# A change to a kernel

A Trainium2 kernel in raw Bass. Each change is traced through the code before it is run; then its result is given, and at the end why.

## The inputs

From the reference program:

~~~python
D_MODEL = 1024
BATCH = 1
SEQ = 512
DEPTH = 2
GRID_W = 64
CTX_LEN = 256
N_EVEN = (DEPTH + 1) // 2
N_ODD = DEPTH // 2
EPS = 1e-6
NEG_INF = -1e30
ROPE_THETA = 10000.0
BLOCK = 128
HG_WIDTH = D_MODEL // 2
HG_HEAD_DIM = 128
HG_HEADS = HG_WIDTH // HG_HEAD_DIM
HG_CHUNK = 64
SW_HEAD_DIM = 64
SW_Q_HEADS = (D_MODEL // 2) // SW_HEAD_DIM
SW_KV_HEADS = 2
WINDOW = 128
AB_CUTS = [HG_WIDTH, 2 * HG_WIDTH, 3 * HG_WIDTH, 4 * HG_WIDTH, 5 * HG_WIDTH,
           5 * HG_WIDTH + SW_Q_HEADS * SW_HEAD_DIM,
           5 * HG_WIDTH + (SW_Q_HEADS + SW_KV_HEADS) * SW_HEAD_DIM]
AB_IN = 5 * HG_WIDTH + (SW_Q_HEADS + 2 * SW_KV_HEADS) * SW_HEAD_DIM
AB_MIX = HG_WIDTH + SW_Q_HEADS * SW_HEAD_DIM
GA_HEAD_DIM = 128
GA_Q_HEADS = D_MODEL // GA_HEAD_DIM
GA_KV_HEADS = 2
GA_CUTS = [GA_Q_HEADS * GA_HEAD_DIM, (GA_Q_HEADS + GA_KV_HEADS) * GA_HEAD_DIM]
GA_IN = (GA_Q_HEADS + 2 * GA_KV_HEADS) * GA_HEAD_DIM
PEER_HEADS = 8
PEER_N_KEYS = 128
PEER_KEY_DIM = 256
def setup_inputs(seed: int = 0) -> dict:
    key = jax.random.key(seed)
    ks = jax.random.split(key, 24)
    d = D_MODEL
    return {
        'x': _normal(ks[0], (BATCH, SEQ, d), 1.0),
        'c': _normal(ks[1], (BATCH, d), 1.0),
        'ctx': _normal(ks[2], (BATCH, CTX_LEN, d), 1.0),
        'c_ctx': _normal(ks[3], (d,), 1.0),
        'ada_w': _normal(ks[4], (DEPTH, d, 6 * d), 0.5 * d ** -0.5),
        'ada_b': _normal(ks[5], (DEPTH, 6 * d), 0.01),
        'norm_mix_g': 1.0 + _normal(ks[6], (DEPTH, d), 0.05),
        'norm_ffn_g': 1.0 + _normal(ks[7], (DEPTH, d), 0.05),
        'ab_w_in': _normal(ks[8], (N_EVEN, d, AB_IN), d ** -0.5),
        'ab_w_out': _normal(ks[9], (N_EVEN, AB_MIX, d), AB_MIX ** -0.5),
        'hg_lb_logits': _normal(ks[10], (N_EVEN + 1, HG_WIDTH), 1.0),
        'hg_norm_g': 1.0 + _normal(ks[11], (N_EVEN, HG_HEAD_DIM), 0.05),
        'sw_sink': _normal(ks[12], (N_EVEN, SW_Q_HEADS), 0.5),
        'ga_w_in': _normal(ks[13], (N_ODD, d, GA_IN), d ** -0.5),
        'ga_w_out': _normal(ks[14], (N_ODD, GA_Q_HEADS * GA_HEAD_DIM, d), (GA_Q_HEADS * GA_HEAD_DIM) ** -0.5),
        'ga_q_norm_g': 1.0 + _normal(ks[15], (N_ODD, GA_HEAD_DIM), 0.05),
        'ga_k_norm_g': 1.0 + _normal(ks[16], (N_ODD, GA_HEAD_DIM), 0.05),
        'peer_w_q': _normal(ks[17], (DEPTH, d, PEER_HEADS * PEER_KEY_DIM), d ** -0.5),
        'peer_sub_keys': _normal(ks[18], (DEPTH, PEER_HEADS, 2, PEER_N_KEYS, PEER_HALF), PEER_HALF ** -0.5),
        'peer_u': _normal(ks[19], (DEPTH, PEER_N_EXPERTS, d), d ** -0.5),
        'peer_v': _normal(ks[20], (DEPTH, PEER_N_EXPERTS, d), 1.0),
        'final_norm_g': 1.0 + _normal(ks[21], (d,), 0.05),
    }
def setup_inputs(seed=0):
    import zlib
    import numpy as np
    out = dict(_drawn_inputs(seed))
    spreads = {}
    factors = {'sw_sink': 8.0, 'ga_q_norm_g': 8.0, 'ga_k_norm_g': 8.0}
    for name, (base, spread) in spreads.items():
        noise = np.random.default_rng([zlib.crc32(name.encode()), seed]).standard_normal(out[name].shape)
        drawn = base * np.exp(spread * noise) if base else spread * noise
        out[name] = jnp.asarray(drawn.astype(out[name].dtype))
    for name, factor in factors.items():
        out[name] = (out[name] * factor).astype(out[name].dtype)
    return out
~~~

## The kernel

This version passes the check below. Parts that the changes do not touch are left out, as marked.

~~~python
from contextlib import ExitStack
import numpy as np
import concourse.bass as bass
from concourse import mybir
P = 128
D = 1024
DC = D // P
NX, NCTX = 512, 256
T = NX + NCTX
NT = T // P
NTX = NX // P
EPS = 1e-6
# ... lines 13 to 23 left out
KEYS = 128
EXPERTS = KEYS * KEYS
PH = 8
TOPK = 16
PICKS = PH * TOPK
# ... lines 29 to 43 left out
class Core:
# ... lines 45 to 48 left out
    def opener(self, ctx, phase):
# ... lines 50 to 56 left out
        def sb(name, shape, dt=F32):
            return ctx.enter_context(nc.sbuf_tensor(f"{phase}_{name}", shape, dt))
        def ps(name, shape, dt=F32):
            return ctx.enter_context(nc.psum_tensor(f"{phase}_{name}", shape, dt))
# ... lines 61 to 71 left out
def wait_plain(engine, sem, value, passed):
    engine.wait_ge(sem, value)
    if not isinstance(value, int):
        engine.sem_inc(passed, 1)
# ... lines 76 to 81 left out
MOD_GROUPS = 6 * D // MOD_GC
MOD_FIRST = 2 * D // MOD_GC
MOD_EARLY = [(0, g) for g in range(MOD_FIRST)]
MOD_LATE = [(0, g) for g in range(MOD_FIRST, MOD_GROUPS)] + [(1, g) for g in range(MOD_GROUPS)]
def add_bias(core, layer, lo, hi, sums):
    bias = core.vecs[:, V_BIAS + 48 * layer + lo:V_BIAS + 48 * layer + hi]
    return core.nc.vector.tensor_tensor(core.modc[:, layer, :, lo:hi].rearrange("p k m -> p m k"),
                                        sums.rearrange("p (m k) -> p m k", k=2),
                                        bias.unsqueeze(2).to_broadcast([P, hi - lo, 2]), ALU.add)
def apply_gain(core, layer, part):
    gain = (V_GMIX if part == 1 else V_GFFN) + 8 * layer
    for kind in range(2):
        v = core.modc[:, layer, kind, part * 8:part * 8 + 8]
        last = core.nc.vector.scalar_tensor_tensor(out=v, in0=v, scalar=1.0, in1=core.vecs[:, gain:gain + 8],
                                                   op0=ALU.add, op1=ALU.mult)
    return last
class Modulation:
# ... lines 99 to 112 left out
    def load(self, sp):
        for n, (layer, g) in enumerate(self.groups):
# ... lines 115 to 117 left out
            src = self.core.dram["ada_w"][layer].rearrange("(c p) n -> p c n", p=P)
            sp.dma_start(self.w[:, n % self.RING], src[:, :, g * MOD_GC:(g + 1) * MOD_GC]).then_inc(
# ... lines 120 to 158 left out
def modulation(core):
    nc = core.nc
    with ExitStack() as ctx:
        sb, ps, sem = core.opener(ctx, "mod")
# ... lines 163 to 166 left out
        square = sb("square", [P, D])
# ... lines 168 to 187 left out
        def _(act):
            for i in range(NT):
                src = core.dram["x"][i * P:(i + 1) * P, :] if i < NTX else core.dram["ctx"][(i - NTX) * P:(i - NTX + 1) * P, :]
                act.dma_start(core.h[:, i, :], src).then_inc(s_x[i], 16)
# ... lines 192 to 196 left out
            for i in range(NT):
# ... lines 198 to 202 left out
                nc.scalar.activation(ssq[:, i:i + 1], ssq[:, i:i + 1], ACT.Sqrt, scale=1.0 / D,
                                     bias=core.eps[:]).then_inc(s_std, 1)
        @block.vector
        def _(dve):
# ... lines 207 to 211 left out
            nc.vector.tensor_tensor(core.pairs[:], core.ident[0:4, 0:2], core.ident[0:4, 2:4], ALU.add)
# ... lines 213 to 217 left out
            link(nc.vector.tensor_scalar(t2, t2, 1.0, None, ALU.add))
            link(nc.vector.reciprocal(t2, t2))
            link(nc.vector.tensor_tensor(silu[:].rearrange("p c k -> p (c k)"), t2, core.vecs[:, V_C:V_C + 16],
                                         ALU.mult))
# ... lines 222 to 224 left out
            link(nc.vector.tensor_tensor(lbw[:, 8:12], lbw[:, 0:4], lbw[:, 4:8], ALU.add))
            link(nc.vector.reciprocal(lbw[:, 8:12], lbw[:, 8:12]))
            link(nc.vector.tensor_tensor(core.lb[:, 0:4], lbw[:, 0:4], lbw[:, 8:12], ALU.mult))
            link(nc.vector.tensor_scalar(core.lb[:, 4:8], core.lb[:, 0:4], -1.0, 1.0, ALU.mult, ALU.add))
            count = len(MOD_EARLY)
            for n in range(count + 1):
# ... lines 231 to 235 left out
                if i >= 0:
                    dve.wait_ge(s_std, i + 1)
                    link(nc.vector.reciprocal(ssq[:, i:i + 1], ssq[:, i:i + 1]))
                    link(nc.vector.tensor_scalar(core.h[:, i, :], core.h[:, i, :], ssq[:, i:i + 1], None, ALU.mult))
# ... lines 240 to 242 left out
class LateModulation(Modulation):
    def __init__(self, core, sb, ps, sem):
        super().__init__(core, MOD_LATE, sb, ps, sem)
        self.rows = sb("modrows", [96, 2, P])
        self.s_modc, self.s_turned = sem("modc"), sem("turned")
        self.s_rows, self.s_out = sem("modrows_made"), sem("modrows_out")
    def store(self, sp):
        for layer in range(2):
            sp.wait_ge(self.s_rows, layer + 1)
            sp.dma_start(self.core.dram["modr"][layer].rearrange("k (r q) -> (k r) q", q=P),
                         self.rows[:, layer, :]).then_inc(self.s_out, 16)
# ... lines 254 to 265 left out
        for layer in range(2):
# ... lines 267 to 270 left out
    def move_rows(self, dve):
        dve.wait_ge(self.s_turned, 1)
        for layer in range(2):
            self.core.nc.vector.tensor_copy(self.rows[:, layer, :],
                                            self.bank[0:96, layer * P:(layer + 1) * P]).then_inc(self.s_rows, 1)
def project(core, layer, feat, featT, tokV, ntok_cols, q_tiles, sums=None):
# ... lines 277 to 290 left out
    with ExitStack() as ctx:
        sb, ps, sem = core.opener(ctx, f"proj{layer}")
# ... lines 293 to 298 left out
        if layer == 0:
            aT = tokV[:].rearrange("p i n -> p (i n)")[:, 0:2 * D].rearrange("p (a c t) -> p a c t", a=2, t=P)
        else:
            aT = sb("aT", [P, 2, DC, P])[:]
        xn = featT[:, feat - 3:feat, :].rearrange("p m t -> p (m t)")[:, 0:2 * D].rearrange("p (a d) -> p a d", a=2)
# ... lines 304 to 320 left out
        def evacuate(eng, i):
            kind = 0 if i < NTX else 1
            if i >= 2:
                eng.wait_ge(s_aL, i - 1)
            for g in groups(i):
                eng.wait_ge(s_tr, g + 1)
                for c2 in range(2):
                    c = 2 * (g % 4) + c2
                    last = nc.scalar.activation(aT[:, i % 2, c, :], pt[:, g % 4, c2 * P:(c2 + 1) * P],
                                                ACT.Identity, scale=core.modc[:, layer, kind, 8 + c:9 + c],
                                                bias=core.modc[:, layer, kind, c:c + 1])
# ... lines 332 to 340 left out
        def _(sp):
            values = wtd.rearrange("p (c n) -> p c n", c=DC)
            for n, m in enumerate(order):
                if n >= WR:
                    sp.wait_ge(s_wL, n - WR + 1)
                if m < feat:
                    src = wfd[m].rearrange("p (c n) -> p c n", c=DC)
                else:
                    src = values[:, :, (m - feat) * P:(m - feat + 1) * P]
                sp.dma_start(wf[:, n % WR], src).then_inc(s_wf[n % WR], 16)
# ... lines 351 to 364 left out
        def _(act):
            for i in range(NT):
# ... lines 367 to 374 left out
                nc.scalar.activation(rstd[:, i:i + 1], ssq[:, i:i + 1], ACT.Sqrt, scale=1.0 / D,
# ... lines 376 to 381 left out
            def move_unit(n):
                m = order[n]
                act.wait_ge(s_f, n + 1)
                src = pf[:, n % 2].rearrange("p a n -> p (a n)")[:, 0:width(m)]
# ... lines 386 to 392 left out
                nc.scalar.activation(dst, src, ACT.Copy).then_inc(s_fe[n % 2], 1)
# ... lines 394 to 410 left out
        def _(dve):
# ... lines 412 to 422 left out
            for i in range(NT):
# ... lines 424 to 433 left out
                nc.vector.tensor_scalar(xn[:, i % 2, :], h[:, i, :], rstd[:, i:i + 1], None,
                                        ALU.mult).then_inc(s_xn, 1)
# ... lines 436 to 446 left out
            def gate(m):
                e, r = work[:, 0, m % 2], work[:, 1, m % 2]
                dve.wait_ge(s_exp, m + 1)
                link(nc.vector.tensor_scalar(r, e, 1.0, None, ALU.add))
                link(nc.vector.reciprocal(r, r))
                if is_forget(m):
                    hd = (m - F_FF) % HG_HEADS
                    lb, omlb = core.lb[:, hd:hd + 1], core.lb[:, 4 + hd:5 + hd]
                    link(nc.vector.scalar_tensor_tensor(out=featT[:, m, :], in0=e, scalar=omlb, in1=r,
                                                        op0=ALU.mult, op1=ALU.mult))
                    nc.vector.tensor_scalar(r, r, omlb, lb, ALU.mult, ALU.add).then_inc(s_forget, 1)
                else:
                    link(nc.vector.tensor_tensor(featT[:, m, :], featT[:, m, :], r, ALU.mult))
            def running_sums(m):
                if m in forgets:
                    dve.wait_ge(s_logf, forgets.index(m) + 1)
                    for s in range(NT):
                        last = nc.vector.tensor_tensor_scan(sums[:, m - F_FF, s, 1:P + 1], core.ones[:],
                                                            work[:, 1, m % 2, s * P:(s + 1) * P], 0.0,
                                                            ALU.mult, ALU.add)
# ... lines 467 to 470 left out
            for n, m in enumerate(order):
                high_weights(n + 2)
                if m < GATED:
                    bound(m)
                    gate(m)
# ... lines 476 to 518 left out
def hgrn(core, featT, tokV, C):
# ... lines 520 to 526 left out
    with ExitStack() as ctx:
        sb, ps, sem = core.opener(ctx, "hgrn")
# ... lines 529 to 544 left out
        S = {n: sem(n) for n in names}
# ... lines 546 to 653 left out
        def _(dve):
# ... lines 655 to 666 left out
            def scale_ends(hd):
# ... lines 668 to 670 left out
                nc.vector.tensor_tensor(qe[:, hb], qe[:, hb], q, ALU.mult)
                nc.vector.tensor_tensor(ke[:], ke[:], featT[:, F_FF + hd:F_FB + hd + 1:HG_HEADS, :], ALU.mult).then_inc(S["kqe"], 1)
            def carry_states(hd):
                hb = hd % 2
                for b in range(NB):
# ... lines 676 to 679 left out
                    else:
                        dve.wait_ge(S["state"], hd * NB + b)
                        ins = nc.vector.scalar_tensor_tensor(
                            out=state[:, hb, r, n + 1, :], in0=state[:, hb, r, n, :],
                            scalar=decay[:, hb, r, ORDER[r][n]:ORDER[r][n] + 1],
                            in1=pKV[:, b % 4, :], op0=ALU.mult, op1=ALU.add)
                    ins.then_inc(S["state"], 1)
            def scale_levels(hd, u, levels):
                q = featT[:, F_Q + hd, u * UW:(u + 1) * UW]
                for l in levels:
# ... lines 690 to 692 left out
                    nc.vector.tensor_tensor(kq[:, u, 1, l, :], kq[:, u, 1, l, :], q, ALU.mult)
                    nc.vector.tensor_tensor(left, left, halves(keys(hd, FORWARD), u, m)[0], ALU.mult)
                    nc.vector.tensor_tensor(right, right, halves(keys(hd, BACKWARD), u, m)[1],
                                            ALU.mult).then_inc(S["kq"], 1)
            def mask_pairs(n):
# ... lines 698 to 700 left out
                nc.vector.tensor_tensor(pm[:, n % 2], pP[:, n % 2], mask[:], ALU.mult).then_inc(S["pm"], 1)
# ... lines 702 to 727 left out
            for hd in range(HG_HEADS):
# ... lines 729 to 731 left out
                link(nc.vector.scalar_tensor_tensor(out=o, in0=o, scalar=core.vecs[:, V_HGN:V_HGN + 1], in1=std,
                                                    op0=ALU.mult, op1=ALU.mult))
                link(nc.vector.tensor_tensor(o, o, featT[:, F_G + hd, :], ALU.mult))
# ... lines 735 to 807 left out
def attention(core, layer, featT, tokV):
# ... lines 809 to 815 left out
    NBLK = NT if windowed else NTX
    CTX_TILES = [4, 5]
    LATE_FROM = 2
    def key_tiles(b):
        if not windowed:
            return CTX_TILES + list(range(NTX))
        if b >= NTX:
            return CTX_TILES
        return CTX_TILES + [k for k in (b - 1, b, b + 1) if 0 <= k < NTX]
# ... lines 825 to 841 left out
    with ExitStack() as ctx:
        sb, ps, sem = core.opener(ctx, f"att{layer}")
# ... lines 844 to 867 left out
        S = {n: sem(n) for n in names}
# ... lines 869 to 872 left out
        def _(sp):
# ... lines 874 to 878 left out
            if windowed:
                late.load(sp)
                sp.dma_start(core.h[:, 0:NTX, :], core.dram["x"].rearrange("(i p) d -> p i d", p=P)).then_inc(S["ahead"], 16)
                sp.dma_start(core.h[:, NTX:NT, :], core.dram["ctx"].rearrange("(i p) d -> p i d", p=P)).then_inc(S["ahead"], 16)
# ... lines 883 to 888 left out
        def _(pool):
            pool.wait_ge(S["const"], 64)
            for n, m in enumerate(rot_tiles):
# ... lines 892 to 895 left out
                nc.gpsimd.tensor_tensor(xc[:, n % 2, :], featT[:, m, 0:NX], cos[:], ALU.mult).then_inc(S["cos"], 1)
# ... lines 897 to 956 left out
        def _(dve):
            link = linker(dve, S["link"])
            link(nc.vector.tensor_scalar(nsink[:], core.vecs[:, V_SINK:V_SINK + HEADS], -1.0, None, ALU.mult))
            dve.wait_ge(S["const"], 64)
            def normalise(n):
# ... lines 962 to 966 left out
                nc.vector.scalar_tensor_tensor(out=x, in0=x, scalar=core.vecs[:, gain:gain + 1],
                                               in1=inv[:, n, 0:w], op0=ALU.mult,
                                               op1=ALU.mult).then_inc(S["normed"], 1)
            def rotate(n):
                m = rot_tiles[n]
                dve.wait_ge(S["rot"], n + 1)
                link(nc.vector.tensor_tensor(xs[:, n % 2, :], pX[:, 512 * (n % 2):512 * (n % 2) + 512], sin[:], ALU.mult))
                dve.wait_ge(S["cos"], n + 1)
                nc.vector.tensor_tensor(featT[:, m, 0:NX], xs[:, n % 2, :], xc[:, n % 2, :],
                                        ALU.add).then_inc(S["ready"], 1)
# ... lines 977 to 987 left out
            def maxima(n):
# ... lines 989 to 992 left out
                if windowed:
                    ins = nc.vector.tensor_scalar(negmax[:, n % 16:n % 16 + 1], mx[:, n % 2:n % 2 + 1], -scale,
                                                  nsink[:, pos:pos + 1], ALU.mult, ALU.min)
                else:
                    ins = nc.vector.tensor_scalar(negmax[:, n % 16:n % 16 + 1], mx[:, n % 2:n % 2 + 1], -scale,
                                                  None, ALU.mult)
# ... lines 999 to 1006 left out
            def divide(b):
                dve.wait_ge(S["PV"], (b + 1) * HEADS)
                rs = rowsum[:, b % 2, :]
                if windowed:
                    dve.wait_ge(S["es"], (b + 1) * HEADS)
                    link(nc.vector.tensor_tensor(rs, rs, esink[:, b % 2, :], ALU.add))
# ... lines 1013 to 1015 left out
                nc.vector.tensor_tensor(otok[:].rearrange("p (h d) -> p h d", d=dh),
                                        pO[:].rearrange("p (h d) -> p h d", d=dh),
                                        rs.unsqueeze(2).to_broadcast([P, HEADS, dh]), ALU.mult).then_inc(S["norm"], 1)
# ... lines 1019 to 1036 left out
        def _(pe):
# ... lines 1038 to 1060 left out
            def scores(n):
# ... lines 1062 to 1066 left out
                for at, k, w in runs(keys):
                    masked = [(j, 0 if keys[j] == b - 1 else 1) for j in range(at, at + w)
                              if windowed and b < NTX and k < NTX and keys[j] != b]
# ... lines 1070 to 1079 left out
                if n >= 1:
                    pe.wait_ge(S["evA"], n)
                    if wide_before[n]:
                        pe.wait_ge(S["evB"], wide_before[n])
                if b > 1 or (b == 1 and jobs[n][1] > 0):
                    pe.wait_ge(S["OTe"], b if jobs[n][1] > 0 else b - 1)
                for j in range(len(key_tiles(b))):
                    last = nc.tensor.transpose(pX[:, j * P:(j + 1) * P], p[:, n % 2, j * P:(j + 1) * P], core.ident[:])
                last.then_inc(S["T"], 1)
            def values(n):
                b, pos = jobs[n]
                _, _, _, cols = head(pos)
                pe.wait_ge(S["evA"], n + 1)
                if wide[n]:
                    pe.wait_ge(S["evB"], wide_before[n + 1])
                if b > 0 and pos == 0:
                    pe.wait_ge(S["norm"], b)
                keys = key_tiles(b)
                for j, k in enumerate(keys):
                    last = nc.tensor.matmul(pO[:, pos * dh:(pos + 1) * dh], pT[:, n % 2, j * P:(j + 1) * P],
                                            tokV[:, k, cols], start=(j == 0), stop=(j == len(keys) - 1))
                last.then_inc(S["PV"], 1)
            def turn_block(b, n):
                pe.wait_ge(S["norm"], b + 1)
                pe.wait_ge(S["evA"], n)
                if wide_before[n]:
                    pe.wait_ge(S["evB"], wide_before[n])
                for j in range(HEADS * dh // P):
                    last = nc.tensor.transpose(pX[:, j * P:(j + 1) * P], otok[:, j * P:(j + 1) * P], core.ident[:])
                last.then_inc(S["OT"], 1)
            scores(0)
            scores(1)
            for n, (b, pos) in enumerate(jobs):
                turn_weights(n)
                if n + 2 < len(jobs):
                    scores(n + 2)
                values(n)
                if pos == 0 and b > 0:
                    turn_block(b - 1, n + 1)
                if windowed and 0 <= n - LATE_FROM < len(MOD_LATE):
                    late.multiply(pe, n - LATE_FROM)
                if windowed and 0 <= n - LATE_FROM - 1 < len(MOD_LATE):
                    late.turn(pe, n - LATE_FROM - 1)
                if windowed and n == LATE_FROM + len(MOD_LATE) + 1:
                    late.turn_rows(pe)
            turn_block(NBLK - 1, len(jobs))
def features(core, count):
    return core.ring[:, 0:count * T].rearrange("p (m t) -> p m t", t=T)
def out_weights(core, layer, f):
    if layer == 0:
        at = F_FB * T + f * D if f < 6 else F_Q * T + (f - 6) * D
    else:
        at = FEAT1 * T + f * D
    return core.ring[:, at:at + D]
def mix_gate(core, layer, kind):
    if layer == 0:
        at = (F_Q * T + 2 * D, F_SK * T)[kind]
    else:
        at = 8 * T
    return core.ring[:, at:at + D]
def peer(core, layer):
    nc = core.nc
    tiles = NT if layer == 0 else NTX
    GROUP = 2
    DIAGS = 4
    EARLY = 4
# ... lines 1146 to 1153 stand in the diff
        sb, ps, sem = core.opener(ctx, f"peer{layer}")
        h = core.h
        wq = sb("wq", [P, DC, 2 * PH * P])
        skT = sb("skT", [P, 2 * PH, KEYS])
        ring = core.ring[:].rearrange("p (r d) -> p r d", r=RING)
        f_cur = sb("f_cur", [P, D])
# ... lines 1160 to 1167 stand in the diff
        topi = sb("topi", [P, 2 * PH, TOPK], U32)
        topf = sb("topf", [P, 2 * PH, TOPK])
        best = sb("best", [P, PH, TOPK])
        besti = sb("besti", [P, PICKS], U32)
        low = sb("low", [P, PICKS], U32)
        lowf = sb("lowf", [P, PICKS])
        highf = sb("highf", [P, PICKS])
        pick1 = sb("pick1", [P, PICKS])
        idx_next = sb("idx_next", [P, PICKS], U32)
        idx_cur = sb("idx_cur", [P, PICKS], U32)
        gate_next = sb("gate_next", [P, PH, TOPK])
        gate_cur = sb("gate_cur", [P, PICKS])
        gsum = sb("gsum", [P, PH])
        dots = sb("dots", [P, PICKS])
        acts = sb("acts", [P, PICKS])
        std = sb("std", [P, 2])
        iota = sb("iota", [P, 32])
        acc = ps("acc", [P, D])
        acc2 = ps("acc2", [P, D])
        stage = ps("stage", [P, 4, 512])
        names = ("w", "iota", "rows", "gate", "ssq", "std", "fn", "tr", "fT", "q", "qT", "s", "sc", "rt", "gsub", "gexp",
                 "routed", "idxA", "idxB", "free", "dot", "gelu", "diag", "accfree", "cur", "h",
                 "passed_pool", "passed_dve", "mixgate", "mixed", "gated", "added", "group")
        S = {n: sem(n) for n in names}
        landed = [sem(f"landed{i}") for i in range(RING)]
        block = ctx.enter_context(nc.Block())
        modr = core.dram["modr"]
        NEG = -3.0e38
        @block.sync
        def _(sp):
            sp.dma_start(iota[:], core.dram["consts"][:, C_IOTA:C_IOTA + 32]).then_inc(S["iota"], 16)
            def modulation_rows(tile):
# ... lines 1200 to 1216 stand in the diff
            modulation_rows(0)
            sp.dma_start(skT[:], core.dram[f"skT{layer}"].rearrange("m d n -> d m n")).then_inc(S["w"], 16)
            src = core.dram[f"wq{layer}"].rearrange("(c p) n -> p c n", p=P)
            for c in range(DC):
                sp.dma_start(wq[:, c, :], src[:, c, :]).then_inc(S["w"], 16)
            for tile in range(tiles):
                if tile + 1 < tiles:
                    modulation_rows(tile + 1)
                gate_rows(tile)
        @block.gpsimd
        def _(pool):
            def copy_half(tile, half):
                lo = 64 * half
                wait_plain(pool, S["routed"], tile + 1, S["passed_pool"])
                nc.gpsimd.tensor_copy(idx_cur[:, lo:lo + 64], idx_next[:, lo:lo + 64]).then_inc(
                    S["idxB" if half else "idxA"], 1)
            def gathers(tile, last):
                for k in range(PICKS):
                    if k == 0:
                        wait_plain(pool, S["idxA"], tile + 1, S["passed_pool"])
                    if k == 16:
                        copy_half(tile, 1)
                    if k == 64:
                        wait_plain(pool, S["idxB"], tile + 1, S["passed_pool"])
                    if k == 112 and not last:
                        copy_half(tile + 1, 0)
                    wait_plain(pool, S["free"], tile * PICKS + (k + 1), S["passed_pool"])
                    nc.gpsimd.indirect_dma_start(
                        ring[:, k % RING, :], None, core.dram[f"uv{layer}"],
                        bass.IndirectOffsetOnAxis(ap=idx_cur[:, k:k + 1], axis=0)).then_inc(landed[k % RING], 16)
            copy_half(0, 0)
            with pool.Fori(0, tiles - 1) as tile:
                gathers(tile, False)
            gathers(tiles - 1, True)
        @block.scalar
        def _(act):
            def root(tile):
                act.wait_ge(S["ssq"], tile + 1)
                nc.scalar.activation(std[:, 1:2], std[:, 0:1], ACT.Sqrt, scale=1.0 / D,
                                     bias=core.eps[:]).then_inc(S["std"], 1)
            def move_f(tile):
                act.wait_ge(S["tr"], tile + 1)
                nc.scalar.activation(rows[:, 0, :], stage[:, 0:2].rearrange("p a n -> p (a n)"),
# ... lines 1260 to 1266 stand in the diff
                nc.scalar.activation(sc[:, 4 * j:4 * j + 4, :].rearrange("p m t -> p (m t)"), stage[:, j % 2, :],
                                     ACT.Copy).then_inc(S["sc"], 1)
            def gate_exp(tile):
                act.wait_ge(S["gsub"], tile + 1)
                nc.scalar.activation(gate_next[:], gate_next[:], ACT.Exp).then_inc(S["gexp"], 1)
            def experts(tile, route):
                for k in range(PICKS):
                    if route:
                        if k == 6:
                            root(tile + 1)
                        if k == 20:
                            move_f(tile + 1)
                        if k in MOVE_Q:
                            move_q(tile + 1, MOVE_Q.index(k))
                        if k in MOVE_SCORES:
                            move_scores(tile + 1, MOVE_SCORES.index(k))
                        if k == 94:
                            gate_exp(tile + 1)
                    if k % GROUP == GROUP - 1:
                        g = k - GROUP + 1
                        act.wait_ge(S["dot"], tile * PICKS + (k + 1))
                        nc.scalar.activation(acts[:, g:k + 1], dots[:, g:k + 1], ACT.Gelu).then_inc(S["gelu"], 1)
            root(0)
            move_f(0)
            for j in range(5):
                if j < 4:
                    move_q(0, j)
                if j > 0:
                    move_scores(0, j - 1)
            gate_exp(0)
            with act.Fori(0, tiles - 1) as tile:
                experts(tile, True)
            experts(tiles - 1, False)
        @block.vector
        def _(dve):
            STEPS = 24
            def linker_of(tile):
                count = [0]
                def link(ins):
                    count[0] += 1
                    ins.then_inc(S["rt"], 1)
                    wait_plain(dve, S["rt"], tile * STEPS + count[0], S["passed_dve"])
                return link, count
            def dyn(x, tile):
                return x[:, tile, :] if isinstance(tile, int) else x[:, bass.ds(tile, 1), :].rearrange("p a d -> p (a d)")
            def squares(tile, link):
                if not isinstance(tile, int):
                    dve.wait_ge(S["tr"], tile)
                    dve.wait_ge(S["h"], tile)
                nc.vector.scalar_tensor_tensor(out=f_next[:], in0=dyn(h, tile), scalar=1.0, in1=dyn(h, tile),
                                               op0=ALU.mult, op1=ALU.mult, accum_out=std[:, 0:1]).then_inc(S["ssq"], 1)
            def normalise(tile, link):
                wait_plain(dve, S["std"], tile + 1, S["passed_dve"])
# ... lines 1320 to 1327 stand in the diff
                return last
            def scores_of(m):
                return sc[:, m, :]
            def search_keys(tile, link, step):
                if step == 0:
                    wait_plain(dve, S["sc"], tile * 4 + 4, S["passed_dve"])
                    link(best8(lambda m: top[:, m, 0:8], scores_of, 2 * PH))
                if step == 1:
                    for m in range(2 * PH):
                        last = nc.vector.max_index(topi[:, m, 0:8], top[:, m, 0:8], sc[:, m, :])
                    link(last)
                if step == 2:
                    for m in range(2 * PH):
                        last = nc.vector.match_replace(sc[:, m, :], top[:, m, 0:8], sc[:, m, :], NEG)
                    link(last)
                if step == 3:
                    link(best8(lambda m: top[:, m, 8:16], scores_of, 2 * PH))
                if step == 4:
                    for m in range(2 * PH):
                        last = nc.vector.max_index(topi[:, m, 8:16], top[:, m, 8:16], sc[:, m, :])
                    link(last)
                    nc.vector.tensor_copy(topf[:], topi[:])
            def search_group(j, link):
                heads = range(4 * j, 4 * j + 4)
                dve.wait_ge(S["sc"], j + 1)
                for half in range(2):
                    found = slice(8 * half, 8 * half + 8)
                    for m in heads:
                        last = nc.vector.max(top[:, m, found], sc[:, m, :])
                    link(last)
                    for m in heads:
                        last = nc.vector.max_index(topi[:, m, found], top[:, m, found], sc[:, m, :])
                    link(last)
                    if half == 0:
                        for m in heads:
                            last = nc.vector.match_replace(sc[:, m, :], top[:, m, found], sc[:, m, :], NEG)
                        link(last)
            cand = sc[:].rearrange("p m n -> p (m n)").rearrange("p (h n) -> p h n", n=TOPK * TOPK)
            by_head = top[:].rearrange("p (h s) k -> p h s k", s=2)
            fkeys = topf[:].rearrange("p (h s) k -> p h s k", s=2)
            def search_candidates(tile, link, step):
                if step == 0:
                    link(nc.vector.tensor_tensor(
                        cand.rearrange("p h (a b) -> p h a b", b=TOPK),
                        by_head[:, :, 0, :].unsqueeze(3).to_broadcast([P, PH, TOPK, TOPK]),
                        by_head[:, :, 1, :].unsqueeze(2).to_broadcast([P, PH, TOPK, TOPK]), ALU.add))
                if step == 1:
                    link(best8(lambda m: best[:, m, 0:8], lambda m: cand[:, m, :], PH))
                if step == 2:
                    for m in range(PH):
                        last = nc.vector.max_index(besti[:, m * TOPK:m * TOPK + 8], best[:, m, 0:8], cand[:, m, :])
                    link(last)
                if step == 3:
                    for m in range(PH):
                        last = nc.vector.match_replace(cand[:, m, :], best[:, m, 0:8], cand[:, m, :], NEG)
                    link(last)
                if step == 4:
                    link(best8(lambda m: best[:, m, 8:16], lambda m: cand[:, m, :], PH))
                if step == 5:
                    for m in range(PH):
                        last = nc.vector.max_index(besti[:, m * TOPK + 8:m * TOPK + 16], best[:, m, 8:16],
                                                   cand[:, m, :])
                    link(last)
            def softmax_in(tile):
                nc.vector.tensor_tensor(gate_next[:], best[:], best[:, :, 0:1].to_broadcast([P, PH, TOPK]),
                                        ALU.subtract).then_inc(S["gsub"], 1)
            def decode(tile, link, step):
# ... lines 1395 to 1401 left out
                if step > 0:
                    side, part = divmod(step - 1, 3)
                    which = (highf, lowf)[side]
                    code = iota[:, 16 * side:16 * side + 16]
                if step > 0 and part == 0:
                    link(nc.vector.tensor_tensor(onehot, which[:].unsqueeze(2).to_broadcast([P, PICKS, TOPK]),
                                                 code.unsqueeze(1).to_broadcast([P, PICKS, TOPK]), ALU.is_equal))
                if step > 0 and part == 1:
                    link(nc.vector.tensor_tensor(byh, byh, fkeys[:, :, side, :].unsqueeze(2).to_broadcast(
                        [P, PH, TOPK, TOPK]), ALU.mult))
                if step > 0 and part == 2:
                    link(nc.vector.tensor_reduce((pick1, lowf)[side][:], onehot, AX, ALU.add))
            def finish_routing(tile, link, count):
# ... lines 1415 to 1417 left out
                link(nc.vector.tensor_reduce(gsum[:], gate_next[:], AX, ALU.add))
# ... lines 1419 to 1421 left out
                nc.vector.tensor_tensor(gate_next[:], gate_next[:],
                                        gsum[:].unsqueeze(2).to_broadcast([P, PH, TOPK]), ALU.mult)
                nc.vector.scalar_tensor_tensor(out=idx_next[:], in0=pick1[:], scalar=float(KEYS), in1=lowf[:],
                                               op0=ALU.mult, op1=ALU.add).then_inc(S["routed"], 1)
            def take_over(tile):
# ... lines 1427 to 1430 left out
                nc.vector.tensor_copy(f_cur[:], f_next[:])
                nc.vector.tensor_copy(gate_cur[:], gate_next[:].rearrange("p h k -> p (h k)")).then_inc(S["cur"], 1)
            def diagonals(tile, g):
# ... lines 1434 to 1436 left out
                for j in range(GROUP):
                    k = g * GROUP + j
                    last = nc.vector.tensor_scalar(diag[:, g % DIAGS, j, :], core.ident[:], acts[:, k:k + 1],
                                                   gate_cur[:, k:k + 1], ALU.mult, ALU.mult)
                last.then_inc(S["diag"], 1)
            def end_tile(tile):
                dve.wait_ge(S["free"], tile * PICKS + (PICKS + RING))
                dve.wait_ge(S["gate"], tile * 16 + 16)
                nc.vector.tensor_tensor(f_next[:], acc[:], gate_row, ALU.mult).then_inc(S["accfree"], 1)
                dve.wait_ge(S["accfree"], tile + 2)
                nc.vector.tensor_tensor(dyn(h, tile), dyn(h, tile), f_next[:], ALU.add).then_inc(S["h"], 1)
            def dot(tile, k):
                dve.wait_ge(landed[k % RING], tile * (PICKS // RING * 16) + 16 * (k // RING + 1))
                slot = ring[:, k % RING, 0:D]
                nc.vector.tensor_tensor_reduce(slot, slot, f_cur[:], 1.0, 0.0, ALU.mult, ALU.add,
# ... lines 1452 to 1484 left out
                    take_over(tile + 1)
                    first_dots(tile + 1)
                end_tile(tile)
            gated = diag[:].rearrange("p a g n -> p (a g n)")
            def add_mixed(i):
                dve.wait_ge(S["mixed"], i + 1)
                if i > 0:
                    dve.wait_ge(S["added"], i)
                nc.vector.tensor_tensor(gated, (acc, acc2)[i % 2][:], mix_gate(core, layer, 0 if i < NTX else 1),
                                        ALU.mult).then_inc(S["gated"], 1)
                dve.wait_ge(S["gated"], i + 1)
                nc.vector.tensor_tensor(h[:, i, :], h[:, i, :], gated, ALU.add).then_inc(S["added"], 1)
            dve.wait_ge(S["iota"], 16)
            dve.wait_ge(S["mixgate"], 16 * kinds)
            link, count = linker_of(0)
            add_mixed(0)
            dve.wait_ge(S["added"], 1)
            squares(0, link)
            normalise(0, link)
            for i in range(1, MIXED_FIRST):
                add_mixed(i)
            left = list(range(MIXED_FIRST, tiles))
            link_group = linker(dve, S["group"])
            for j in range(4):
                search_group(j, link_group)
            nc.vector.tensor_copy(topf[:], topi[:])
            dve.sem_inc(S["rt"], 5)
            count[0] += 5
            for step in range(6):
                search_candidates(0, link, step)
                if step in (2, 4):
                    add_mixed(left.pop(0))
            softmax_in(0)
            for step in range(len(DECODE)):
                decode(0, link, step)
            finish_routing(0, link, count)
            for i in left:
                add_mixed(i)
            dve.wait_ge(S["added"], tiles)
            dve.sem_inc(S["accfree"], 1)
            dve.sem_inc(S["free"], RING)
            dve.sem_inc(S["h"], 1)
            take_over(0)
            first_dots(0)
            with dve.Fori(0, tiles - 1) as tile:
                experts(tile, True)
            experts(tiles - 1, False)
        @block.tensor
        def _(pe):
            def turn_f(tile):
                pe.wait_ge(S["fn"], tile + 1)
                for c in range(DC):
                    last = nc.tensor.transpose(stage[:, c // 4, (c % 4) * P:(c % 4 + 1) * P],
                                               f_next[:, c * P:(c + 1) * P], core.ident[:])
                last.then_inc(S["tr"], 1)
            def queries(tile, m):
                if m == 0:
                    pe.wait_ge(S["fT"], tile + 1)
                if m % 4 == 0 and m >= 8:
                    pe.wait_ge(S["qT"], tile * 4 + (m // 4 - 1))
                for c in range(DC):
                    last = nc.tensor.matmul(stage[:, 2 + (m // 4) % 2, (m % 4) * P:(m % 4 + 1) * P],
                                            wq[:, c, m * P:(m + 1) * P], fT[:, c, :], start=(c == 0), stop=(c == DC - 1))
                if m % 4 == 3:
                    last.then_inc(S["q"], 1)
            def key_scores(tile, j):
                pe.wait_ge(S["qT"], tile * 4 + (j + 1))
# ... lines 1552 to 1558 stand in the diff
                pe.wait_ge(S["accfree"], tile + 1)
                for k in range(PICKS):
                    if route:
                        if k == 14:
                            turn_f(tile + 1)
                        if 18 <= k < 50 and k % 2 == 0:
                            queries(tile + 1, (k - 18) // 2)
                        if k in KEY_SCORES:
                            key_scores(tile + 1, KEY_SCORES.index(k))
                    if k % GROUP == 0:
                        pe.wait_ge(S["diag"], tile * (PICKS // GROUP) + (k // GROUP + 1))
                    for half in range(2):
                        last = nc.tensor.matmul(acc[:, half * 512:half * 512 + 512], diag[:, (k // GROUP) % DIAGS, k % GROUP, :],
                                                ring[:, k % RING, D + half * 512:D + half * 512 + 512],
                                                start=(k == 0), stop=(k == PICKS - 1))
                    last.then_inc(S["free"], 1)
            def mixed_out(i):
                if i >= 2:
                    pe.wait_ge(S["gated"], i - 1)
                for half in range(2):
                    for f, m in enumerate(mixed):
                        last = nc.tensor.matmul((acc, acc2)[i % 2][:, half * 512:half * 512 + 512],
                                                core.ring[:, m * T + i * P:m * T + (i + 1) * P],
                                                out_weights(core, layer, f)[:, half * 512:half * 512 + 512],
                                                start=(f == 0), stop=(f == DC - 1))
                last.then_inc(S["mixed"], 1)
            for i in range(MIXED_FIRST):
                mixed_out(i)
            turn_f(0)
            pe.wait_ge(S["w"], 16 * (1 + DC))
            for j in range(5):
                if j < 4:
                    for m in range(4 * j, 4 * j + 4):
                        queries(0, m)
                if j > 0:
                    key_scores(0, j - 1)
            for i in range(MIXED_FIRST, tiles):
                mixed_out(i)
            with pe.Fori(0, tiles - 1) as tile:
                experts(tile, True)
            experts(tiles - 1, False)
def final_norm(core):
    nc = core.nc
    with ExitStack() as ctx:
        sb, ps, sem = core.opener(ctx, "fin")
        gain = sb("gain", [P, D])
        out = sb("out", [P, NTX, D])
        ssq = sb("ssq", [P, NTX])
        s_gain, s_ssq, s_std, s_link, s_y, s_out = (sem(n) for n in ("gain", "ssq", "std", "link", "y", "out"))
        block = ctx.enter_context(nc.Block())
        @block.sync
        def _(sp):
            sp.dma_start(gain[:], core.dram["final_g"].partition_broadcast(P)).then_inc(s_gain, 16)
            dst = core.dram["out"].rearrange("(i p) d -> p i d", p=P)
            for i in range(NTX):
                sp.wait_ge(s_y, i + 1)
                sp.dma_start(dst[:, i, :], out[:, i, :]).then_inc(s_out, 16)
            sp.wait_ge(s_out, 16 * NTX)
        @block.scalar
        def _(act):
            for i in range(NTX):
                nc.scalar.activation(out[:, i, :], core.h[:, i, :], ACT.Square,
                                     accum_out=ssq[:, i:i + 1]).then_inc(s_ssq, 1)
            act.wait_ge(s_ssq, NTX)
            nc.scalar.activation(ssq[:], ssq[:], ACT.Sqrt, scale=1.0 / D, bias=core.eps[:]).then_inc(s_std, 1)
        @block.vector
        def _(dve):
# ... lines 1626 to 1629 left out
            for i in range(NTX):
                nc.vector.scalar_tensor_tensor(out=out[:, i, :], in0=core.h[:, i, :], scalar=ssq[:, i:i + 1],
                                               in1=gain[:], op0=ALU.mult, op1=ALU.mult).then_inc(s_y, 1)
PHASES = ("mod", "proj0", "hgrn", "att0", "peer0", "proj1", "att1", "peer1", "fin")
def trunk(nc, dram, phases=PHASES):
    core = Core(nc, dram)
    with ExitStack() as ctx:
        def keep(name, shape):
            return ctx.enter_context(nc.sbuf_tensor(name, shape, F32))
        core.h = keep("h", [P, NT, D])
# ... lines 1640 to 1644 left out
        core.ring = keep("ring", [P, RING * 2 * D])
# ... lines 1646 to 1704 left out
def laid_out(i):
# ... lines 1706 to 1722 left out
    a["wf0"] = feat.reshape(DC, P, FEAT0, P).transpose(2, 1, 0, 3).reshape(FEAT0, P, D)
# ... lines 1724 to 1726 left out
    a["wf1"] = w[:, 0:10 * P].reshape(DC, P, FEAT1, P).transpose(2, 1, 0, 3).reshape(FEAT1, P, D)
# ... lines 1728 to 1731 left out
    for l in range(2):
        a[f"wq{l}"] = i["peer_w_q"][l]
        a[f"skT{l}"] = i["peer_sub_keys"][l].reshape(2 * PH, KEYS, P).transpose(0, 2, 1)
# ... lines 1735 to 1738 left out
def build(nc, arrays, phases=PHASES):
    dram = {k: nc.dram_tensor(f"in_{k}", v.shape, mybir.dt.from_np(v.dtype), kind="ExternalInput").ap()
            for k, v in arrays.items()}
    dram["out"] = nc.dram_tensor("out_y", (NX, D), F32, kind="ExternalOutput").ap()
    dram["modr"] = nc.dram_tensor("modr", (2, 2, 6 * D), F32, kind="Internal").ap()
    trunk(nc, dram, phases)
def kernel(**inputs):
# ... lines 1746 to 1751 left out
    return r.results[0]["out_y"].reshape(1, NX, D)
~~~

## The check

Each version is built for the chip and then run in the instruction-level simulator with its race detector on. The run must end, and the outputs must be finite and agree with the reference within bounds. A version can fail by a data race, a semaphore race, a deadlock, NaN or inf, wrong values, a read of memory that it has not written, or a refusal by the build. The simulator fills memory that was never written with NaN and refuses most reads of bytes that still belong to an earlier tile.

## Change 1, to the kernel above

~~~diff
--- before.py
+++ after.py
@@ -1146,8 +1146,8 @@
     mixed = [F_FF, F_FF + 1, F_FF + 2, F_FF + 3, F_SQ, F_SQ + 1, F_SQ + 2, F_SQ + 3] if layer == 0 else list(range(8))
     kinds = 2 if layer == 0 else 1
     MOVE_Q = (30, 38, 46, 54)
-    KEY_SCORES = (50, 52, 56, 58)
-    MOVE_SCORES = (56, 58, 62, 64)
+    KEY_SCORES = (36, 44, 52, 58)
+    MOVE_SCORES = (44, 52, 60, 64)
     MIXED_FIRST = 2 if layer == 0 else 1
     DECODE = (89, 90, 92, 93, 95, 97, 98)
     with ExitStack() as ctx:
@@ -1160,8 +1160,10 @@
         f_next = sb("f_next", [P, D])
         rows = sb("rows", [P, 2, D])
         fT = rows[:, 0, :].rearrange("p (c t) -> p c t", t=P)
-        gate_row = rows[:, 1, :]
-        qT = sb("qT", [P, 2 * PH, P])
+        gate = sb("gate", [P, D])
+        gate_row = gate[:]
+        shift_row, gain_row = rows[:, 0, :], rows[:, 1, :]
+        qT = sb("qT", [P, 2, 4, P])
         sc = sb("sc", [P, 2 * PH, KEYS])
         diag = sb("diag", [P, DIAGS, GROUP, P])
         top = sb("top", [P, 2 * PH, TOPK])
@@ -1200,17 +1202,25 @@
                 kind = 0 if tile < NTX else 1
                 if tile > 0:
                     sp.wait_ge(S["q"], 4 * tile)
-                    if tile > 1:
-                        sp.wait_ge(S["accfree"], tile)
-                for part in range(2):
-                    src = modr[layer, kind, (3 + part) * D:(4 + part) * D]
-                    sp.dma_start(rows[:, part, :], src.partition_broadcast(P)).then_inc(S["rows"], 16)
+                src = modr[layer, kind, 3 * D:4 * D]
+                sp.dma_start(shift_row, src.partition_broadcast(P)).then_inc(S["rows"], 16)
+                if tile in (0, NTX):
+                    if tile > 0:
+                        sp.wait_ge(S["fn"], tile)
+                    src = modr[layer, kind, 4 * D:5 * D]
+                    sp.dma_start(gain_row, src.partition_broadcast(P)).then_inc(S["rows"], 16)
+                else:
+                    sp.sem_inc(S["rows"], 16)
             def gate_rows(tile):
                 kind = 0 if tile < NTX else 1
-                if tile:
-                    sp.wait_ge(S["accfree"], tile + 1)
-                sp.wait_ge(S["fn"], min(tile + 2, tiles))
-                sp.dma_start(gate_row, modr[layer, kind, 5 * D:6 * D].partition_broadcast(P)).then_inc(S["gate"], 16)
+                if tile in (0, NTX):
+                    if tile > 0:
+                        sp.wait_ge(S["accfree"], tile + 1)
+                    src = modr[layer, kind, 5 * D:6 * D]
+                    sp.dma_start(gate_row, src.partition_broadcast(P)).then_inc(S["gate"], 16)
+                else:
+                    sp.wait_ge(S["gate"], 16 * tile)
+                    sp.sem_inc(S["gate"], 16)
             for kind in range(kinds):
                 sp.dma_start(mix_gate(core, layer, kind), modr[layer, kind, 2 * D:3 * D].partition_broadcast(P)).then_inc(
                     S["mixgate"], 16)
@@ -1260,7 +1270,9 @@
                                      ACT.Copy).then_inc(S["fT"], 1)
             def move_q(tile, j):
                 act.wait_ge(S["q"], tile * 4 + (j + 1))
-                nc.scalar.activation(qT[:, 4 * j:4 * j + 4, :].rearrange("p m t -> p (m t)"), stage[:, 2 + j % 2, :],
+                if j >= 2:
+                    act.wait_ge(S["s"], tile * 4 + (j - 1))
+                nc.scalar.activation(qT[:, j % 2].rearrange("p m t -> p (m t)"), stage[:, 2 + j % 2, :],
                                      ACT.Copy).then_inc(S["qT"], 1)
             def move_scores(tile, j):
                 act.wait_ge(S["s"], tile * 4 + (j + 1))
@@ -1320,8 +1332,8 @@
                 link(nc.vector.reciprocal(std[:, 1:2], std[:, 1:2]))
                 dve.wait_ge(S["rows"], tile * 32 + 32)
                 link(nc.vector.scalar_tensor_tensor(out=f_next[:], in0=dyn(h, tile), scalar=std[:, 1:2],
-                                                    in1=rows[:, 1, :], op0=ALU.mult, op1=ALU.mult))
-                nc.vector.tensor_tensor(f_next[:], f_next[:], rows[:, 0, :], ALU.add).then_inc(S["fn"], 1)
+                                                    in1=gain_row, op0=ALU.mult, op1=ALU.mult))
+                nc.vector.tensor_tensor(f_next[:], f_next[:], shift_row, ALU.add).then_inc(S["fn"], 1)
             def best8(dst, src, count):
                 for m in range(count):
                     last = nc.vector.max(dst(m), src(m))
@@ -1552,7 +1564,7 @@
                 if j >= 2:
                     pe.wait_ge(S["sc"], tile * 4 + (j - 1))
                 for m in range(4 * j, 4 * j + 4):
-                    last = nc.tensor.matmul(stage[:, j % 2, (m % 4) * P:(m % 4 + 1) * P], qT[:, m, :], skT[:, m, :],
+                    last = nc.tensor.matmul(stage[:, j % 2, (m % 4) * P:(m % 4 + 1) * P], qT[:, j % 2, m % 4, :], skT[:, m, :],
                                             start=True, stop=True)
                 last.then_inc(S["s"], 1)
             def experts(tile, route):
~~~

### Trace

1. The diff, hunk by hunk.
 - `KEY_SCORES` and `MOVE_SCORES` move earlier. They touch `stage` banks 0/1, `sc`, and semaphores s and sc.
 - `gate_row` becomes its own buffer `gate` [P, D]. `shift_row` is `rows[:, 0]` (the same bytes as `fT`) and `gain_row` is `rows[:, 1]`. `qT` shrinks to [P, 2, 4, P].
 - SP loads gain and gate only for tiles 0 and NTX = 4, and otherwise uses `sem_inc`. The old accfree and fn waits go or change.
 - `move_q` writes `qT[:, j % 2]` with a new wait on s.
 - `normalise` reads the renamed rows.
 - `key_scores` reads `qT[:, j % 2, m % 4, :]`.

2. Space and operands. Old `qT` was 16·128·4 = 8192 bytes per partition; the new one is 8·128·4 = 4096. `gate` adds 1024·4 = 4096. The net change is 0 bytes. `qT[:, j % 2]` flattens to 512 contiguous columns, matching `stage[:, 2 + j % 2, :]`. The stationary operand is still 128 by 128. A tensor and a semaphore with the same label already coexist as "iota" and "rows". Nothing is refused here.

3. `qT` reuse within a tile. Does j = 2 overwrite slot 0 too early? `act.wait_ge(S["s"], tile * 4 + (j - 1))` gives s >= 4·tile + 1, which is the increment on the last matmul of `key_scores(0)`, the reader of slot 0. For j = 3, s >= 4·tile + 2, so `key_scores(1)` is done with slot 1. The Trainium skill's TensorE page states that matmuls complete in program order, so the last one covers the group.

4. `qT` reuse across tiles. `move_q(tile+1, 0)` and `(…, 1)` have no s wait. ACT has already run `move_scores(tile, 3)`, which waits s >= 4·tile + 4, so all readers of both slots are finished. The read side waits `qT >= tile*4 + (j+1)`, which names the write of slot j % 2. The next writer of that slot waits for the read. Closed.

5. Prologue order, traced for a cycle.
 - PE: queries 0–3; queries 4–7, ks0; queries 8–11 (qT >= 1), ks1; queries 12–15 (qT >= 2), ks2 (qT >= 3, sc >= 1); ks3 (qT >= 4, sc >= 2).
 - ACT: mq0; mq1, ms0 (s >= 1); mq2 (q >= 3, s >= 1), ms1; mq3 (q >= 4, s >= 2), ms2; ms3.
 - ks0 needs only mq0. mq2 needs ks0 and queries 8–11, which need mq0. ks2 needs mq2 and ms0. mq3 needs ks1. ks3 needs mq3 and ms1. There is no cycle.

6. Main loop, traced for a cycle. Queries m run at k = 18 + 2m.
 - PE ks0 at 36 needs ACT 30; ks1 at 44 needs ACT 38; ks2 at 52 needs ACT 46 and sc from ACT 44; ks3 at 58 needs ACT 54 and sc from ACT 52.
 - ACT mq0 at 30 needs PE 24; mq1 at 38 needs PE 32; mq2 at 46 needs PE 40 and s from PE 36; mq3 at 54 needs PE 48 and s from PE 44.
 - ACT ms0 at 44 needs PE 36; ms1 at 52 needs PE 44; ms2 at 60 needs PE 52; ms3 at 64 needs PE 58.
 - Each PE step listed here waits for an ACT step at least 4 earlier, and each ACT step for a PE step at least 6 earlier. The passing schedule already holds the same gaps: queries m = 8 at 34 on ACT 30, and ms0 at 56 on PE 50.
 - PE at k needs a diagonal fed by the gelu at k or k+1, before the ACT step that waits. The DVE loop lines and RING are left out, but no printed wait reverses these distances. The last move stays at 64, so the DVE wait `sc >= tile*4 + 4` is no later.

7. PSUM banks with the earlier scores. ks0 now falls between queries m = 9 and m = 10. Queries use bank 2 + (m//4) % 2, scores use banks 0 and 1, and `acc` is separate, so no `start` clears an open group. Bank 0 and 1 readers from `move_f` are finished, since queries m = 0 waited on fT. ks2 and ks3 wait on sc for their bank. ACT reading bank 0 while PE writes bank 1 is no conflict.

8. `sc` written at ACT 44 instead of 56. `cand` aliases `sc`; could routing of the previous tile still use it? ACT at 44 has waited for 44 dots of the current tile, far past the EARLY = 4 first dots, and those follow `finish_routing` and `take_over` on DVE. The routing results consumed by the final link precede them. The decode aliases are left out, but decode also precedes `take_over`. Closed.

9. `shift_row`. For tile n >= 1, SP waits q >= 4n: every query of tile n−1 has read `fT`, and before them came `move_f` and the fn instruction that read the old shift. `move_f(n)` overwrites it only after tr, hence after fn(n). Both directions are ordered.

10. `gain_row`. It is loaded at tile 0 and kept for 1–3; `move_f` writes only `rows[:, 0, :]`, and gate no longer lands there. At tile 4, `fn >= 4` says `normalise(3)` has read it. Tile 5 reuses it. Layer 1 has four tiles and loads once. Kind 0 covers 0–3 and kind 1 covers 4–5, so the values are right.

11. The rows count. DVE waits for 32·tile + 32. Tile 1: 32 from tile 0, then DMA 16 and `sem_inc` 16, giving 64. The early `sem_inc` alone gives 48, so the DMA is required. Can tile 2 increments help meet 64? They follow q >= 8, which follows fn(1), which follows that wait. Tile 4 has two DMAs for 160. No mixed satisfaction.

12. The gate count and buffer.
 - DMA 16 at tile 0; tile 1 waits gate >= 16, then increments to 32; tiles 2 and 3 give 48 and 64. The added wait prevents `sem_inc` from standing in for the unfinished DMA, so `end_tile(0)` at 16 really sees the load.
 - Running ahead only raises the value, and the increments are totally ordered.
 - Tile 4 waits accfree >= 5: one initial increment plus end_tile 0–3, each attached to the multiply that reads `gate_row`. Then the DMA brings 80. Tile 5 waits for 80 and reaches 96, matching `tile*16 + 16`.
 - The Trainium skill's DMA page advises a dedicated semaphore that is 0 at first DMA use. It is 0 there, and step 11 and this ordering cover the mixing.

13. SP deadlock. `gate_rows(0)` follows a wait q >= 4 from the prologue. `gate_rows(3)` follows q >= 16, produced in `experts(2)`. `gate_rows(4)` follows q >= 20 from `experts(3)`, then accfree 5 from `end_tile(3)`; on DVE it is first needed by `end_tile(4)`. No cycle. The dropped `fn >= min(tile+2, tiles)` wait guarded the shared row, which is now split.

14. Weighing. No fault was found. The riskiest new access is the write of `qT[:, j % 2]` at j = 2, closed by the new wait on s; next is the gate reload at tile 4, closed by accfree >= 5. The remaining doubt lies in left-out DVE loop lines. The forecast is a pass.

Verdict before the run: it passes the check (chance of passing: 88 in 100).

### Result

The version passed the check.

## Why change 1 passed

A near version failed with a semaphore race:

~~~text
SemaphoreRace: DVE (I-10692) waits for semaphore $103 peer0_gate >= 16, which can be met by SP (I-7433) (incremented it to 16) and also by SP (I-7437) (incremented it to 32): on hardware the wait may pass after either.
~~~

From that version to this one:

~~~diff
--- before.py
+++ after.py
@@ -1220,4 +1220,5 @@
                     sp.dma_start(gate_row, src.partition_broadcast(P)).then_inc(S["gate"], 16)
                 else:
+                    sp.wait_ge(S["gate"], 16 * tile)
                     sp.sem_inc(S["gate"], 16)
             for kind in range(kinds):
~~~

The most fragile place is the `gate` semaphore in `gate_rows`, where tile 0 raises it by a DMA and tiles 1 to 3 raise it by `sp.sem_inc(S["gate"], 16)`. A DMA's 16 arrives only when its data has landed, while a bare increment follows SP's own progress. `sp.wait_ge(S["gate"], 16 * tile)` holds tile 1's increment until the count is 16, so `end_tile(0)`, waiting for `tile * 16 + 16` = 16, can be met only by the load.

The near version lacks exactly that line. Its message says DVE's wait for `peer0_gate >= 16` can be met by I-7433 (to 16) or by I-7437 (to 32). These are likely the tile 0 DMA and tile 1's `sem_inc`. On a chip the early increment could supply counts for an unfinished load, and the multiply by `gate_row` could read bytes not yet landed (not run). The rule comes from the message. The Trainium skill's DMA page agrees: only the full 16 of that DMA means its data landed, and other increments on the same semaphore that may arrive while it is in flight can fill that count early.

At tile 4 the reload waits `accfree` >= 5 (one initial increment plus tiles 0 to 3) and brings 80. Tile 5 waits for 80 and gives 96.

`rows` needs no such line: tile 1's 64 requires the shift DMA's 16 as well as the increment, and tile 2's increments follow q >= 8.

The trace in hindsight. The forecast was right. Step 12 decided it: it says the added wait "prevents `sem_inc` from standing in for the unfinished DMA", which is the race that the near version shows. Step 11 makes the matching count for `rows`. Step 14 ranks the `qT` write as riskiest, with the gate reload at tile 4 next; the near version's run points instead to tile 0's gate load. Step 8 (no alias of `sc` still in use when `move_scores` runs at 44) and step 6 (the DVE loop) rested partly on left-out lines; the result settles both for the simulator only.

To carry over. When a change replaces some DMA loads on a semaphore by bare `sem_inc` calls to keep its count, check for each consumer that its wait value cannot be reached by an increment while the DMA it stands for is still in flight.
